# A change to a kernel

A Trainium2 kernel in raw Bass. Each change is traced through the code before it is run; then its result is given, and at the end why.

## The inputs

From the reference program:

~~~python
D_MODEL = 1024
BATCH = 1
SEQ = 256
DEPTH = 2
CONV_WIDTH = 512
CONV_GROUPS = 8
CONV_K = 3
MLA_HEADS = 8
MLA_Q_LORA = 256
MLA_KV_LORA = 128
MLA_NOPE = 64
MLA_ROPE = 32
MLA_V = 64
MLA_QK = MLA_NOPE + MLA_ROPE
ROPE_THETA = 10000.0
DIL_PATTERNS = ((128, 1), (512, 4), (2048, 16))
DIL_GROUPS = len(DIL_PATTERNS)
DIL_HEADS = 8
DIL_HEAD_DIM = 64
DIL_WIDTH = DIL_HEADS * DIL_HEAD_DIM
N_BRANCH = 3
Q_BLOCK = 128
EPS = 1e-6
SPLIT_SIZES = ((CONV_WIDTH,) * 4
               + (MLA_Q_LORA, MLA_KV_LORA, MLA_ROPE, MLA_HEADS * MLA_V)
               + (DIL_GROUPS * DIL_WIDTH,) * 3 + (DIL_WIDTH,)
               + (N_BRANCH * D_MODEL,))
SPLIT_POINTS = tuple(int(v) for v in np.cumsum(SPLIT_SIZES)[:-1])
N_IN = int(sum(SPLIT_SIZES))
DEPTH_2 = 1
CTX_LEN = 256
GRID_W = 64
HEAD_DIM = 64
GQA_HEADS = 8
GQA_KV_HEADS = 2
GQA_GROUP = GQA_HEADS // GQA_KV_HEADS
DIFF_HEADS = 4
DIFF_V_DIM = 2 * HEAD_DIM
MIX_WIDTH = GQA_HEADS * HEAD_DIM + DIFF_HEADS * DIFF_V_DIM
def setup_inputs(seed=0):
    out = dict(first_inputs(seed))
    for name, value in second_inputs(seed + 1).items():
        if name != "x":
            out[name + "_2"] = value
    return out
def setup_inputs(seed=0):
    import zlib
    import numpy as np
    out = dict(_drawn_inputs(seed))
    spreads = {}
    factors = {'conv_b': 3.55,
     'q_a_norm_g': 8.0,
     'kv_a_norm_g': 8.0,
     'mla_q_norm_g': 7.841,
     'mla_k_norm_g': 7.309,
     'dil_q_norm_g': 8.0,
     'dil_k_norm_g': 6.934,
     'g_attn_2': 4.295,
     'gqa_q_norm_2': 8.0,
     'gqa_k_norm_2': 8.0,
     'diff_subln_2': 22.935,
     'b_router_2': 42.808,
     'b_in_2': 52.11,
     'b_out_2': 64.0,
     'g_ffn_2': 7.562}
    for name, (base, spread) in spreads.items():
        noise = np.random.default_rng([zlib.crc32(name.encode()), seed]).standard_normal(out[name].shape)
        drawn = base * np.exp(spread * noise) if base else spread * noise
        out[name] = jnp.asarray(drawn.astype(out[name].dtype))
    for name, factor in factors.items():
        out[name] = (out[name] * factor).astype(out[name].dtype)
    return out
~~~

## The kernel

This version passes the check below. Parts that the changes do not touch are left out, as marked.

~~~python
from contextlib import ExitStack
import concourse.bass as bass
from concourse import mybir
F32 = mybir.dt.float32
F32R = mybir.dt.float32r
I32 = mybir.dt.int32
ALU = mybir.AluOpType
ACT = mybir.ActivationFunctionType
AX = mybir.AxisListType
P = 128
T = 256
TT = T // P
D = 1024
DC = D // P
LAYERS = 2
EPS = 1e-6
W = 512
HALF = 64
MQK, MROPE, MHEADS = 96, 32, 8
GROUPS, DHEADS = 3, 8
NEXP = 32
TOPK = 4
SLOTS = 64
MAXJOBS = 16
MASKED = -1.0e30
LRING = 2
PARTS = 3
RING = 4
# ... lines 29 to 31 left out
COL_BZ, COL_DQ, COL_DK, COL_DV, COL_CZ, COL_GATE = 2464, 2976, 4512, 6048, 7584, 8096
N_IN = 11168
# ... lines 34 to 41 stand in the diff
LATENT += [("mkv", None, (h, t)) for h in range(2) for t in range(TT)]
LONG = [("lora", ())] + [(kind, (g,)) for kind in ("dq", "dk", "dv") for g in range(GROUPS)]
LONG += [("z", (0,)), ("z", (1,))]
for n_, (kind, who) in enumerate(LONG):
# ... lines 46 to 61 left out
NU = len(UNITS)
NT = 28
# ... lines 64 to 67 left out
QUARTER = {u: 4 * i for i, (_, u) in enumerate(SPLIT)}
NQ_PREP, NQ_FILL, NQ_MERGED = QUARTER[PREP], QUARTER[FILL], QUARTER[MERGED]
# ... lines 70 to 79 stand in the diff
         if UNITS[u][0] in ("mq", "mkv") or UNITS[u][2][-1] == 0]
MEAN_OF = {u: i for i, us in enumerate(MEANS) for u in us}
# ... lines 82 to 92 left out
JOBS = [("mla", h) for h in range(0, MHEADS, 2)]
# ... lines 94 to 97 left out
for job in JOBS:
# ... lines 99 to 113 left out
BUNITS = [("ka", 0, (t,)) for t in (2, 3, 0, 1)]
# ... lines 115 to 120 left out
BADA = len(BUNITS)
BUNITS += [("ada", (7, 8, 11, 12)[n], (n,)) for n in range(4)]
BQKV = len(BUNITS)
# ... lines 124 to 145 left out
BBANK = [BANKS - 1 if x[0] == "ada" else u % BANKS for u, x in enumerate(BUNITS)]
# ... lines 147 to 155 left out
assert PARKED % 2 == 0
LAYER_PARAMS = dict(norm_g=DC, b_gate=3 * DC, conv_w=12, conv_b=4, q_a=2, kv_a=1, dil_q=3, dil_k=3,
                    mla_q=MQK, mla_k=MQK)
# ... lines 159 to 165 stand in the diff
        out[name] = (at, n)
        at += n
    return out, at
# ... lines 169 to 174 left out
def build(nc, c_in, xT, ctxT, consts, layer_params, block_params, w_in, w_uq, w_ukv, w_out_a, w_out_b, w_out_c,
          w_o, w_ada, w_qkv, w_o2, e_in, eb_in, e_out, eb_out, out, sizes=None, debug=None):
    PER = sizes or CHAINED
    with ExitStack() as ctx:
        def sb(name, shape, dt=F32):
            return ctx.enter_context(nc.sbuf_tensor(name, shape, dt))
        def sem(name):
            return ctx.enter_context(nc.semaphore(name))
        with ExitStack() as before_block:
            def early(name, shape, dt):
                return before_block.enter_context(nc.sbuf_tensor(name, shape, dt))
# ... lines 186 to 189 left out
        assert 2 * PARTS * 2 * W + DC * T <= (RING - LRING) * TILE
# ... lines 191 to 198 stand in the diff
        x = sb("x", [P, DC, T])
# ... lines 200 to 205 left out
        with ExitStack() as before_space:
            before_space.enter_context(nc.sbuf_tensor("before_latent", [P, LATENT_AT], F32))
            latent_r = before_space.enter_context(nc.sbuf_tensor("latent_r", [P, 2 * MHEADS, T], F32R))
# ... lines 209 to 215 stand in the diff
        conv = upper[:, 6144:7168].rearrange("p (c t) -> p c t", t=T)
        tanh_z = upper[:, 7168:7680]
        square = upper[:, 7680:8192]
        square2 = upper[:, 7168:8192].rearrange("p (a n) -> p a n", a=2)
        top = [0]
# ... lines 221 to 234 left out
        varx, rsx = square[:, 0:T], square[:, T:2 * T]
        stat = take(2, 16)
# ... lines 237 to 242 stand in the diff
        phase0 = top[0]
# ... lines 244 to 246 left out
        dv = take(TT, 3 * W)
# ... lines 248 to 261 left out
        squares_x = merged_x = dv.rearrange("p a b -> p (a b)")[:, 0:DC * T].rearrange("p (c t) -> p c t", t=T)
        normed_x = dkT[:, 0:DC, :]
        assert top[0] <= 20888, top[0]
        top[0] = phase0
# ... lines 266 to 271 left out
        bvarx = take(T)
# ... lines 273 to 278 left out
        sub_diag = hc[:, 4:8, :].rearrange("p c (t n) -> p (c t) n", t=TT)
# ... lines 280 to 286 stand in the diff
        va = take(4, P)
# ... lines 288 to 296 left out
        top[0] = routed
# ... lines 298 to 317 left out
        gate = take(TT, NEXP)
# ... lines 319 to 337 left out
        jt, jt2 = (space[:, jt_at + i * MAXJOBS * 96:jt_at + (i + 1) * MAXJOBS * 96].rearrange("p (a b) -> p a b", b=96)
                   for i in range(2))
        jobe = take(MAXJOBS)
        jobs_ = take(MAXJOBS)
# ... lines 342 to 344 left out
        def c_(name):
            a, n = CP[name]
            return cst[:, a:a + n]
# ... lines 348 to 351 left out
        def b_(name, i=0, n=None):
            a, m = BP[name]
            return bpar[:, a + i:a + i + (n or m)]
        ident = c_("ident")
        bank = [ctx.enter_context(nc.psum_tensor(f"bank{i}", [P, W], F32)) for i in range(BANKS)]
        score = ctx.enter_context(nc.psum_tensor("score", [P, 2 * W], F32))
        flip = ctx.enter_context(nc.psum_tensor("flip", [P, W], F32))
        mixed = ctx.enter_context(nc.psum_tensor("mixed", [P, W], F32))
# ... lines 360 to 364 left out
        c_loaded = sem("c_loaded")
# ... lines 366 to 377 left out
        unit_done = sem("unit_done")
        bank_free = [sem(f"bank_free{i}") for i in range(BANKS + 2)]
        scored = sem("scored")
        score_free = sem("score_free")
# ... lines 382 to 387 stand in the diff
        copied = sem("copied")
# ... lines 389 to 402 left out
        silu_ready = sem("silu_ready")
# ... lines 404 to 460 left out
        x_ready = sem("x_ready")
# ... lines 462 to 468 stand in the diff
            return l * sum(b == BANK[u] for b in BANK) + sum(b == BANK[u] for b in BANK[:u]) + 2
        def done(l, u):
            return (l + 1) * NU + u + 1
# ... lines 472 to 490 left out
            return NN + FIRST_ROUND[j]
# ... lines 492 to 498 stand in the diff
        F_MOE = len(BFLIPS)
        def tok_place(t, q):
            return ((flip[:, :], score[:, 0:W])[t], (score[:, W:2 * W], bank[BBANK[BQKV]][:, :])[t])[q]
# ... lines 502 to 508 left out
        def block_sync(sp):
            sp.wait_ge(mixed_free, MIXED0 + 1)
# ... lines 511 to 532 left out
            def expert(e, m, first=0):
# ... lines 534 to 558 left out
            sp.wait_ge(unit_done, bdone(NBU - 1))
# ... lines 560 to 569 left out
            with sp.If(n_jobs > 0):
                with sp.Fori(0, n_jobs) as i:
                    e = sp.value_load(jobi[0:1, bass.ds(i, 1)], min_val=0, max_val=NEXP - 1)
                    expert(e, i + NEXP)
            for i in range(DC // 2):
# ... lines 575 to 590 stand in the diff
            pe.sem_inc(mused, 4)
            pe.sem_inc(scattered, 1)
            def start(u):
                tl = BUNITS[u][1]
                before = LAYERS * 16 * NT // LRING if tl % RING < LRING else 0
                pe.wait_ge(landed[tl % RING], before + 16 * (tl // RING + 1))
                pe.wait_ge(bank_free[BBANK[u]], bfreed(u) - 1)
            def place(u):
                return bank[BBANK[u]], ring[:, BUNITS[u][1] % RING, :].rearrange("p (c n) -> p c n", c=DC)
            pe.wait_ge(bsquared, 1)
            for c in range(DC):
                ins = pe.matmul(score[:, W:W + T], ones, ctx_squares[:, c, :], start=c == 0, stop=c == DC - 1)
            ins.then_inc(scored, 1)
            def project(u, parts=(0, 1)):
                kind, _, who = BUNITS[u]
                if 0 in parts:
# ... lines 607 to 613 stand in the diff
                t = who[0]
                n = 256 if kind == "ka" else W
# ... lines 616 to 624 left out
                if 1 in parts:
                    ins.then_inc(unit_done, 1)
            def turn(u):
                r = BTURNED.index(u)
                pe.wait_ge(bqn_ready, r + 1)
                pe.wait_ge(flip_free, FLIP0 + BFLIPS.index(("turn", u)) + 1)
# ... lines 631 to 642 left out
            def mixed_out(u, part, chunks=(0, 1)):
                b, w8 = place(u)
# ... lines 645 to 696 left out
            for j in range(NBJ + 1):
# ... lines 698 to 704 left out
                if j == NGQA + 1:
                    for u in range(BADA - 4, BADA):
                        pe.wait_ge(bank_free[BBANK[u]], bfreed(u))
# ... lines 708 to 717 left out
            pe.wait_ge(score_free, score_left(S_SUB))
            for i in range(2 * DIFFS):
                ins = pe.matmul(score[:, i:i + 1], hc[:, i // TT, (i % TT) * P:(i % TT + 1) * P], ones[:, 0:1],
# ... lines 721 to 730 stand in the diff
                for i in range(4 * k, 4 * k + 4):
                    ins = pe.matmul(score[:, i * P:(i + 1) * P], ones, sub_diag[:, i, :], start=True, stop=True)
                ins.then_inc(spread_done, 1)
            def tokens(i):
                pe.wait_ge(bank_free[BBANK[BQKV + i]], bfreed(BQKV + i))
                if i == 0:
                    pe.wait_ge(wr_ready, 1)
                    pe.wait_ge(score_free, score_left(S_SUB + 1))
                    pe.wait_ge(flip_free, FLIP0 + F_MOE + 1)
                    pe.wait_ge(mixed_free, MIXED0 + M_LOGITS + 1)
                if i % 2:
                    pe.wait_ge(tok_squared, i)
                for t in range(TT):
                    for c in (2 * i, 2 * i + 1):
                        at = (c % 4) * P
                        ins = pe.transpose(tok_place(t, c // 4)[:, at:at + P], x[:, c, t * P:(t + 1) * P], ident)
                ins.then_inc(x_turned, 1)
                if i == 2:
                    pe.matmul(base_place[:, 0:NEXP], ones, wr_sum, start=True, stop=True).then_inc(base_done, 1)
# ... lines 750 to 786 left out
            def expert_in(m, hh, biased, here=False, behind=False):
# ... lines 788 to 797 left out
                for j in range(3):
# ... lines 799 to 806 left out
                    if j == 1:
                        pe.wait_ge(onehot_ready, biased)
                        for which in range(2):
                            for blk in range(2):
                                at = which * D + blk * W
# ... lines 812 to 915 left out
        def block_scalar(act):
            def stream_root(n, s):
                act.wait_ge(bvar, n)
                act.activation(brsx, bvarx, ACT.Sqrt).then_inc(broot, 1)
            for s, (dst, which) in enumerate(((h, 0), (hc, 1))):
                stream_root(s + 1, s)
                for c in range(DC):
                    act.wait_ge(bscaled, s * DC + c + 1)
                    act.activation(dst[:, c, :], dst[:, c, :], ACT.Identity,
                                   bias=mod[:, c, which:which + 1]).then_inc(bh_ready, 1)
            def evacuate_block(u):
                kind, _, who = BUNITS[u]
                b = bank[BBANK[u]]
                if kind in ("qa", "ka"):
                    n = BNORMED.index(u)
                    act.wait_ge(unit_done, bdone(u))
# ... lines 932 to 936 left out
                    act.activation(rs, var, ACT.Sqrt).then_inc(brootu, 1)
# ... lines 938 to 946 stand in the diff
                act.wait_ge(flipped, FLIP0 + BFLIPS.index(("turn", u)) + 1)
                v = flip[:, :].rearrange("p (a t) -> p a t", t=P)
                n = 2 if kind == "ka" else 4
                dst = dict(qa=qaT, ka=kaT, qb=qbT, kb=kbT)[kind][:, 0:n, t * P:(t + 1) * P]
# ... lines 951 to 959 left out
            def squares_of_job(j):
                act.wait_ge(mixed_free, MIXED0 + j + 2)
# ... lines 962 to 997 left out
            for i in range(NBU - BQKV):
                act.wait_ge(x_turned, i + 1)
                for t in range(TT):
                    half = tok_place(t, i // 2)[:, (i % 2) * T:(i % 2 + 1) * T]
# ... lines 1002 to 1060 left out
        def block_vector(dve, link, steps, base):
            def to(shape, v, axis=1):
                return v.unsqueeze(axis).broadcast_to(shape)
# ... lines 1064 to 1067 left out
            dve.tensor_reduce(lam[:, 0:2], lamt, AX.X, ALU.add).then_inc(lam_in, 1)
            DONE_ADA = LAYERS * 4 * ADAS
            link(dve.tensor_tensor(mod[:, 0:DONE_ADA, :], mod[:, 0:DONE_ADA, :],
                                   to([P, DONE_ADA, 2], b_("b_ada", 0, DONE_ADA), 2), ALU.add))
            SH1, SC1, GT1, SH2, SC2, GT2 = (DC * i for i in range(6))
            def scaled(dst, src, s):
                link(dve.scalar_tensor_tensor(out=gs[:, 0, :], in0=mod[:, SC1:SC1 + DC, s], scalar=1.0,
                                              in1=b_("g_attn"), op0=ALU.add, op1=ALU.mult))
                dve.wait_ge(scored, SCORE0 + s + 1)
                dve.tensor_scalar(bvarx, score[:, s * W:s * W + T], 1.0 / D, EPS, ALU.mult, ALU.add).then_inc(score_free, 1)
                dve.wait_ge(score_free, SCORE0 + s + 2)
                dve.sem_inc(bvar, 1)
                dve.wait_ge(broot, s + 1)
                link(dve.reciprocal(brsx, brsx))
                for c in range(DC):
                    dve.scalar_tensor_tensor(out=dst[:, c, :], in0=src[:, c, :], scalar=gs[:, 0, c:c + 1], in1=brsx,
# ... lines 1084 to 1087 left out
            def rotate(v, cos, sin):
# ... lines 1089 to 1091 left out
                for hf in range(2):
                    dst, other = (x_.rearrange("p a (ax n) -> p a ax n", ax=2) for x_ in (r1, v))
# ... lines 1094 to 1098 left out
            def evacuate_block(u):
                kind, _, who = BUNITS[u]
# ... lines 1101 to 1109 left out
                if kind in ("qa", "ka"):
# ... lines 1111 to 1118 left out
                    dst = q if kind == "qa" else kdup.rearrange("p a b -> p (a b)")[:, 0:P]
# ... lines 1120 to 1129 left out
                else:
                    dst = q
# ... lines 1132 to 1147 left out
            for j in range(NBJ + 1):
# ... lines 1149 to 1174 left out
                if j > 0:
                    kind, hd, t = BJOBS[j - 1]
                    dve.wait_ge(mixed_done, MIXED0 + j)
                    at = hd // 2 if kind == "gqa" else 4 + hd
                    dve.tensor_copy(mix[:, at, t * P:(t + 1) * P], mixed[:, 0:P]).then_inc(mixed_free, 1)
            dve.wait_ge(scored, SCORE0 + S_SUB + 1)
            dve.tensor_scalar(sub_var, score[:, 0:2 * DIFFS], 1.0 / P, EPS, ALU.mult, ALU.add).then_inc(score_free, 1)
            dve.wait_ge(score_free, SCORE0 + S_SUB + 2)
# ... lines 1183 to 1185 left out
            for k in range(2):
                dve.tensor_tensor(sub_diag[:, 4 * k:4 * k + 4, :], to([P, 4, P], ident),
                                  to([P, 4, P], sub_rs[:, 4 * k:4 * k + 4], 2), ALU.mult).then_inc(diag_ready, 1)
            for k in range(2):
                pair = mix[:, 4 + 2 * k:6 + 2 * k, :].rearrange("p a t -> p (a t)")
                dve.wait_ge(spread_done, k + 1)
                ins = dve.scalar_tensor_tensor(out=pair, in0=pair, scalar=b_("subln"), in1=score[:, k * W:(k + 1) * W],
# ... lines 1193 to 1200 stand in the diff
            dve.tensor_tensor(wr_shift, wr, to(wide, shift, 2), ALU.mult)
            link(dve.scalar_tensor_tensor(out=ffn_gain, in0=mod[:, SC2:SC2 + DC, 0], scalar=1.0, in1=b_("g_ffn"),
# ... lines 1203 to 1207 left out
            dve.tensor_reduce(wr_sum, wr_shift.rearrange("p c e -> p e c"), AX.X, ALU.add).then_inc(wr_ready, 1)
# ... lines 1209 to 1211 left out
            for u in range(BQKV, NBU):
                n, p = BUNITS[u][2]
                dve.wait_ge(unit_done, bdone(u))
# ... lines 1215 to 1265 left out
            def gates_of(hh, e, where):
                for t in range(TT):
                    quarters = selg[:, t, :].rearrange("p (a s) -> p a s", s=SLOTS)
                    dst = quarters[:, 0::3, :] if hh == 0 else quarters[:, 1:3, :]
# ... lines 1270 to 1282 left out
            dve.tensor_scalar(gate_half, gate, 0.5, None, ALU.mult).then_inc(gate_in, 1)
            dve.wait_ge(gate_in, 2)
            masks_of(0)
            dve.wait_ge(mixed_done, MIXED0 + M_GATE + 1)
            dve.tensor_copy(gateT[0:NEXP, :], mixed[0:NEXP, 0:T]).then_inc(mixed_free, 1)
# ... lines 1288 to 1292 left out
            while s < 96:
                dst = cand[:, k % 2, :]
                dve.tensor_copy(dst[:, 0:s], src[:, 0:s])
                link(dve.tensor_tensor(dst[:, s:96], src[:, s:96], src[:, 0:96 - s], ALU.add))
                src, s, k = dst, 2 * s, k + 1
            link(dve.tensor_copy(jobi[:, MAXJOBS:MAXJOBS + 1], src[:, 95:96]))
# ... lines 1299 to 1307 stand in the diff
                dve.wait_ge(glu_done, m + 1)
                dve.tensor_scalar(glu[:, hh, :], score[:, 0:W], GLU_LIMIT, None, ALU.min).then_inc(glu_free, 1)
# ... lines 1310 to 1318 left out
            def expert_rows(m, hh):
                dve.wait_ge(eout_done, m + 1)
                dve.tensor_copy(ys[0:HALF, hh, :], mixed[0:HALF, :])
                dve.tensor_copy(ys[HALF:P, 1 - hh, :], mixed[HALF:P, :]).then_inc(eout_free, 1)
# ... lines 1323 to 1370 left out
            dve.tensor_scalar(bvarx, score[:, 0:T], 1.0 / D, EPS, ALU.mult, ALU.add).then_inc(bvar, 1)
# ... lines 1372 to 1379 left out
        def columns(weights, a, n):
# ... lines 1381 to 1387 stand in the diff
            def slot_free(l, n):
                m = (n - LRING) % NT
                if m == NT - 1:
# ... lines 1391 to 1395 left out
                else:
                    sp.wait_ge(unit_done, done(layer, max(u for u, x_ in enumerate(UNITS) if x_[1] == m)))
                sp.sem_inc(asked, 1)
            def tile(l, n, dst, src):
                slot_free(l, n)
                sp.dma_start(dst, src).then_inc(landed[n % LRING], 16)
            def slot(n):
                return ring[:, n % LRING, :].rearrange("p (c n) -> p c n", c=DC)
            for l in range(LAYERS):
# ... lines 1405 to 1439 left out
                sp.sem_inc(landed[(NT - 1) % LRING], 16)
            if debug == "layers":
                for b in range(BANKS):
                    sp.wait_ge(bank_free[b], LAYERS * PER_BANK + 1)
# ... lines 1444 to 1448 left out
        def _(pe):
            pe.sem_inc(unit_done, NU)
            pe.sem_inc(quarter_used, NUSED)
            def bank_left(l, u):
# ... lines 1453 to 1463 stand in the diff
                    for c in range(2):
                        ins = pe.matmul(b[:, 0:384], cT[:, c, t * P:(t + 1) * P],
                                        w_uq_sb[:, c, half * 384:(half + 1) * 384], start=c == 0, stop=c == 1)
                elif kind == "mkv":
                    half, t = who
# ... lines 1469 to 1539 left out
            def scores(l, j, step):
                pe.wait_ge(score_free, l * NS + FIRST_STEP[j] + step + 2)
                job = JOBS[j]
# ... lines 1543 to 1559 left out
            def values(l, j):
                job = JOBS[j]
# ... lines 1562 to 1565 left out
                for r, blocks in enumerate(ROUNDS[j]):
# ... lines 1567 to 1574 left out
                    for i, (w, c) in enumerate(blocks):
                        half = slice(HALF * w, HALF * w + HALF)
# ... lines 1577 to 1587 left out
                    if r == len(ROUNDS[j]) - 1:
                        ins.then_inc(mixed_done, 1)
                    if r == 0 and j + 1 < NJ and len(STEPS[j + 1]) == 2:
                        scores(l, j + 1, 1)
            def sums(l, pieces):
                for i in pieces:
                    if i == 0:
                        pe.wait_ge(score_free, l * NS + 1)
                    pe.wait_ge(squared, l * 4 + i + 1)
                    for c in (2 * i, 2 * i + 1):
                        ins = pe.matmul(score[:, 0:T], ones, squares_x[:, c, :], start=c == 0, stop=c == DC - 1)
                    if i == 3:
                        ins.then_inc(scored, 1)
            pe.wait_ge(ones_ready, 1)
            sums(0, range(2))
            for l in range(LAYERS):
                sums(l, range(2, 4))
                if l == 0:
                    pe.wait_ge(silu_ready, 1)
# ... lines 1607 to 1616 left out
                        unit(l, u)
                pe.wait_ge(flip_free, l * NTR + NN + 1)
# ... lines 1619 to 1624 stand in the diff
                    if j > 0:
                        values(l, j - 1)
                    while taken[0] < sum(QUARTERS[:j + 1]):
                        fill(l)
                    if j == 0:
# ... lines 1630 to 1638 stand in the diff
                    for q in range(4):
                        quarter(l, u, q)
                        if u == NU - 2 and q == 1:
# ... lines 1642 to 1644 left out
                block_tensor(pe)
        @block.scalar
# ... lines 1647 to 1653 stand in the diff
                act.activation(square[:, 0:width], src, ACT.Square).then_inc(squares, 1)
            def squares_of_both(l, u, width):
                act.wait_ge(squares_used, l * NG + MEAN_OF[u] + 1)
                act.wait_ge(unit_done, done(l, u))
                act.activation(square2[:, 0, 0:width], bank_of(u)[:, 0:width], ACT.Square)
                act.wait_ge(unit_done, done(l, u + 1))
# ... lines 1660 to 1663 left out
            def unflip(l, n):
                kind, _, who = UNITS[NORMED[n]]
# ... lines 1666 to 1673 left out
                elif kind in ("dq", "dk"):
                    g = who[0]
                    dst = (dqT if kind == "dq" else dkT)[:, 4 * g:4 * g + 4, cols]
                    ins = act.activation(dst, v[:, 0:4, :], ACT.Copy,
                                         scale=l_("dil_q" if kind == "dq" else "dil_k", g, 1))
                else:
                    half = who[0]
                    dst = (mqT if kind == "mq" else mkT)[0:MQK, 4 * half:4 * half + 4, cols]
# ... lines 1682 to 1684 left out
            def evacuate(l, u):
                kind, _, who = UNITS[u]
                b = bank_of(u)
# ... lines 1688 to 1696 stand in the diff
                    squares_of(l, u, mc.rearrange("p a b -> p (a b)"), 384)
# ... lines 1698 to 1704 left out
                act.wait_ge(unit_done, done(l, u))
# ... lines 1706 to 1708 left out
                elif kind == "dv":
                    g, t = who
                    act.activation(dv[:, t, g * W:(g + 1) * W], b[:, :], ACT.Copy).then_inc(free_of(u), 1)
                elif kind in ("z", "az"):
                    z = ZUNITS.index(u)
                    if z:
                        act.wait_ge(free_of(ZUNITS[z - 1]), freed(l, ZUNITS[z - 1]))
# ... lines 1716 to 1852 left out
        def _(dve):
            steps = [0]
            base = [0]
            def link(ins):
                steps[0] += 1
                ins.then_inc(chain, 1)
                dve.wait_ge(chain, base[0] + steps[0])
            dve.memset(ones, 1.0).then_inc(ones_ready, 1)
            for s in (score_free, mixed_free, squares_used, *bank_free):
                dve.sem_inc(s, 1)
            link(dve.memset(up[:, :, 0:2], 0.0))
# ... lines 1864 to 1872 stand in the diff
                dve.tensor_scalar(l_("dil_q"), l_("dil_q"), HALF ** -0.5, None, ALU.mult)
# ... lines 1874 to 1896 left out
            def gained_tables():
                dve.wait_ge(bpar_loaded, 32)
                for kind, name in (("qa", "gqa_q"), ("ka", "gqa_k")):
                    cos, sin = gained[kind]
                    g = b_(name)
                    dve.tensor_tensor(cos, c_("cosx").rearrange("p (t n) -> p t n", t=TT),
                                      g.unsqueeze(1).broadcast_to([P, TT, HALF]), ALU.mult)
                    for hf in range(2):
                        dst, src = (x_.rearrange("p t (ax n) -> p t ax n", ax=2)[:, :, :, 16 * hf:16 * hf + 16]
# ... lines 1906 to 1912 left out
            def normalize(l, u):
                kind, _, who = UNITS[u]
# ... lines 1915 to 1918 left out
                if kind == "mkv":
                    half = who[0]
# ... lines 1921 to 1949 left out
                if kind == "lora":
# ... lines 1951 to 1954 left out
                    dve.wait_ge(free_of(u), freed(l, u))
                    dve.sem_inc(qn_ready, 1)
                elif kind in ("dq", "dk"):
                    link(dve.tensor_tensor(heads(q, HALF), heads(b[:, :], HALF),
                                           rs[:, r:r + 8].unsqueeze(2).broadcast_to([P, 8, HALF]), ALU.mult))
                    dve.sem_inc(free_of(u), 1)
                    dve.sem_inc(qn_ready, 1)
                else:
# ... lines 1963 to 1965 left out
                    if kind == "mq":
                        dve.sem_inc(free_of(u), 1)
                    g = l_("mla_q" if kind == "mq" else "mla_k").unsqueeze(1).broadcast_to([P, 4, MQK])
                    link(dve.tensor_tensor(qh, qh, g, ALU.mult))
                    cs = c_("cosm")[:, t * 32:(t + 1) * 32].rearrange("p (a two n) -> p a two n", a=1, two=2)
                    sn = c_("sinm")[:, t * 32:(t + 1) * 32].rearrange("p (a two n) -> p a two n", a=1, two=2)
                    rotate(qh[:, :, HALF:MQK].rearrange("p a (two n) -> p a two n", two=2), cs, sn,
                           MROPE).then_inc(qn_ready, 1)
            def evacuate(l, u):
                kind, _, who = UNITS[u]
                b = bank_of(u)
                free = free_of(u)
                if kind in ("dv", "gate", "ada"):
                    return
                if u in NORMED:
                    normalize(l, u)
                    return
                p = who[0] if kind == "merge" else who[-1]
                pair = slice(2 * p, 2 * p + 2)
                both = heads(b[:, :], T)
                if kind in ("z", "az"):
                    dve.wait_ge(z_tanh, l * len(ZUNITS) + ZUNITS.index(u) + 1)
                else:
                    dve.wait_ge(unit_done, done(l, u))
# ... lines 1990 to 1994 left out
                elif kind == "ax":
                    dve.wait_ge(free_of(u - 2), freed(l, u - 2))
# ... lines 1997 to 2010 left out
                elif kind == "merge":
# ... lines 2012 to 2014 left out
                    dst = total if br == 0 else heads(mtmp, T)
# ... lines 2016 to 2041 left out
            def mask(l, j, step):
                job = JOBS[j]
# ... lines 2044 to 2087 left out
            def gated(l, j):
                job = JOBS[j]
                dve.wait_ge(mixed_done, l * NM + j + 2)
# ... lines 2091 to 2093 left out
                dst = y[:, job[1] // 2, cols]
                dve.scalar_tensor_tensor(out=dst, in0=mixed[:, 0:n], scalar=0.5, in1=dst,
                                         op0=ALU.mult, op1=ALU.mult).then_inc(mixed_free, 1)
            for l in range(LAYERS):
                base[0] = l * PER["layer"] + start
                steps[0] = 0
                layer_now[0] = l
                dve.wait_ge(scored, l * NS + 1)
                dve.tensor_scalar(varx, score[:, 0:T], 1.0 / D, EPS, ALU.mult, ALU.add).then_inc(score_free, 1)
                dve.wait_ge(rsx_ready, l + 1)
                link(dve.reciprocal(rsx, rsx))
                for n in range(4):
                    for c in (2 * n, 2 * n + 1):
# ... lines 2107 to 2116 left out
                for j in range(NJ + 1):
# ... lines 2118 to 2125 left out
                    if j > 0:
# ... lines 2127 to 2134 stand in the diff
                        convolve(l, j - 3)
# ... lines 2136 to 2138 left out
                dve.wait_ge(free_of(FILL - 1), freed(l, FILL - 1))
                dve.wait_ge(free_of(FILL - 2), freed(l, FILL - 2))
# ... lines 2141 to 2149 left out
def constants():
# ... lines 2151 to 2166 left out
    inv = 10000.0 ** (-np.arange(16, dtype=np.float32) / 16)
    axes = np.stack([tok // 64, tok % 64], axis=2)
    ang = axes[:, :, :, None] * inv.astype(np.float32)
# ... lines 2170 to 2178 stand in the diff
    import numpy as np
    def f(name):
# ... lines 2181 to 2236 left out
~~~

## The check

Each version is built for the chip and then run in the instruction-level simulator with its race detector on. The run must end, and the outputs must be finite and agree with the reference within bounds. A version can fail by a data race, a semaphore race, a deadlock, NaN or inf, wrong values, a read of memory that it has not written, or a refusal by the build. The simulator fills memory that was never written with NaN and refuses most reads of bytes that still belong to an earlier tile.

## Change 1, to the kernel above

~~~diff
--- before.py
+++ after.py
@@ -34,8 +34,9 @@
 LORA = 416
 N_QKV = 2304
 ADAS = 4
-ADA_AFTER = {1: 1, 3: 2, 5: 3, 7: 4, 9: 5, 10: 6, 11: 7}
-ADA_LOAD = {2: 1, 4: 2, 6: 3, 8: 4, 10: 5, 12: 6, 13: 7}
+STACK = 2 * ADAS
+ADA_AFTER = {1: 1, 3: 2, 5: 3, 6: 4, 8: 5, 9: 6, 10: 7}
+ADA_LOAD = {2: 1, 4: 2, 6: 3, 8: 4, 9: 5, 11: 6, 12: 7}
 UNITS = [("ada", None, (0,))]
 HEAD = len(UNITS)
 LATENT = [("mq", None, (h, t)) for h in range(2) for t in range(TT)]
@@ -70,10 +71,12 @@
 assert NQ % PARTS == 0
 NUSED = 3 * (NQ - NQ_MERGED + NQ_FILL) // 4
 BANKS = 4
-SHORT = [u for u, x in enumerate(UNITS) if x[0] in ("ada", "mq", "mkv")]
-BANK = [BANKS + (SHORT.index(u) + 1) % 2 if u in SHORT else (u - sum(v < u for v in SHORT)) % BANKS for u in range(NU)]
-PER_BANK = (NU - len(SHORT)) // BANKS
-assert (NU - len(SHORT)) % BANKS == 0 and len(SHORT) % 2 == 0 and NT % LRING == 0
+SHORT = [u for u, x in enumerate(UNITS) if x[0] in ("mq", "mkv")]
+ROWS = [u for u, x in enumerate(UNITS) if x[0] == "ada"]
+BANK = [BANKS + (SHORT.index(u) + 1) % 2 if u in SHORT else BANKS + 2 if u in ROWS else
+        (u - sum(v < u for v in SHORT + ROWS)) % BANKS for u in range(NU)]
+PER_BANK = (NU - len(SHORT + ROWS)) // BANKS
+assert (NU - len(SHORT + ROWS)) % BANKS == 0 and len(SHORT) % 2 == 0 and NT % LRING == 0
 NORMED = [u for u, x in enumerate(UNITS) if x[0] in ("lora", "dq", "mq", "mkv", "dk")]
 NN = len(NORMED)
 MEANS = [[u] if UNITS[u][0] in ("mq", "mkv") else [u, u + 1] for u in NORMED
@@ -159,7 +162,7 @@
 BLOCK_PARAMS = dict(b_ada=48, g_attn=DC, g_ffn=DC, g_final=DC, subln=1, gqa_q=HALF,
                     gqa_k=HALF, lam=4 * HALF, b_router=NEXP, w_router=DC * NEXP, slide=7 * 16 + P, low=DC)
 CONSTS = dict(ident=P, cosm=2 * 32, sinm=2 * 32, mask=384, dist=GROUPS * 384, iota=2 * P,
-              cosx=2 * 64, sinx=2 * 64, before=P, pick=2, expert=3 * NEXP, start=3 * NEXP, job=MAXJOBS)
+              cosx=2 * 64, sinx=2 * 64, before=P, pick=2 * STACK, expert=3 * NEXP, start=3, job=MAXJOBS)
 def places(widths):
     at, out = 0, {}
     for name, n in widths.items():
@@ -191,8 +194,9 @@
         ring = sb("ring", [P, MRING, TILE])
         cst = sb("cst", [P, NCP])
         ones = sb("ones", [P, P])[:]
-        cvec = sb("cvec", [P, DC, 2])
-        silu = sb("silu", [P, DC, 32])
+        SILU_AT = 2 * STACK - 2
+        silu = sb("silu", [P, DC * 32 + SILU_AT])
+        silu_cols = silu[:, SILU_AT:SILU_AT + DC * 32].rearrange("p (c n) -> p c n", n=32)[:, :, 0:2]
         mod = sb("mod", [P, 48, 2])
         par = sb("par", [P, LAYERS * NLP])
         layer_now = [0]
@@ -209,7 +213,7 @@
         space = sb("space", [P, 20888])
         upper = ring[:, RING:MRING, :].rearrange("p s n -> p (s n)")
         gates = upper[:, 0:3 * DC * T].rearrange("p (c t) -> p c t", t=T)
-        modrow = upper[:, 0:4 * W].rearrange("p (a n) -> p a n", n=W)
+        modrow = upper[:, 0:T]
         w_uq_sb = upper[:, 4 * W:4 * W + 2 * 768].rearrange("p (c n) -> p c n", c=2)
         w_ukv_sb = upper[:, 4 * W + 2 * 768:4 * W + 2 * 768 + D]
         ada_sb = upper[:, 4608:4608 + DC * T].rearrange("p (c n) -> p c n", c=DC)
@@ -237,6 +241,7 @@
         pair_probs = take(3 * 768)
         probs = pair_probs[:, 0:2 * 1024].rearrange("p (a n) -> p a n", a=2)
         turned = take(2, W)
+        cvec = turned[:, 0, 0:2 * DC].rearrange("p (c b) -> p c b", b=2)
         rope = probs[:, 0, :].rearrange("p (a n) -> p a n", a=2)
         mc = probs[:, 0, P:P + 4 * MQK].rearrange("p (a n) -> p a n", a=4)
         cT = probs[:, 1, 0:3 * T].rearrange("p (a n) -> p a n", a=3)
@@ -280,7 +285,7 @@
         top_qa = top[0]
         qaT = take(4, T)
         kaT = take(2, 2 * T)
-        bmodrow = space[:, top_qa:top[0]].rearrange("p (a n) -> p a n", n=W)
+        bmodrow = space[:, top_qa:top_qa + W]
         qbT = take(4, T)
         kbT = take(4, 2 * T)
         ctx_squares = kbT.rearrange("p a t -> p (a t)").rearrange("p (c t) -> p c t", t=T)
@@ -382,6 +387,7 @@
         flipped = sem("flipped")
         flip_free = sem("flip_free")
         mixed_done = sem("mixed_done")
+        rows_ready = sem("rows_ready")
         mixed_free = sem("mixed_free")
         squares = sem("squares")
         squares_used = sem("squares_used")
@@ -462,7 +468,7 @@
         final_ready = sem("final_ready")
         block = ctx.enter_context(nc.Block())
         def bank_of(u):
-            return bank[BANK[u]] if BANK[u] < BANKS else (mixed, score[:, W:2 * W])[BANK[u] - BANKS]
+            return bank[BANK[u]] if BANK[u] < BANKS else (mixed, score[:, W:2 * W], score[:, T:2 * T])[BANK[u] - BANKS]
         def free_of(u):
             return bank_free[BANK[u]]
         def freed(l, u):
@@ -492,7 +498,8 @@
         def bdone(u):
             return (LAYERS + 1) * NU + u + 1
         def bfreed(u):
-            return LAYERS * PER_BANK + sum(b == BBANK[u] for b in BBANK[:u]) + 2
+            return LAYERS * PER_BANK + sum(b == BBANK[u] for v, b in enumerate(BBANK[:u])
+                                           if not BADA <= v < BQKV - 1) + 2
         SCORE0, FLIP0, MIXED0 = LAYERS * NS, LAYERS * NTR, LAYERS * NM
         S_JOBS, S_SUB = 2, 2 + NBJ
         S_FINAL = S_SUB + 1
@@ -575,16 +582,19 @@
                 sp.wait_ge(final_ready, i + 1)
                 sp.dma_start(out[:, 2 * i:2 * i + 2, :], h[:, 2 * i:2 * i + 2, :]).then_inc(stored, 16)
             sp.wait_ge(stored, 16 * (DC // 2))
-        def ada_rows(pe, b, w8, parts):
+        def ada_rows(pe, b, w8, parts, place, places_all):
             for k in parts:
                 for g in range(4):
                     c = 4 * k + g
-                    ins = pe.matmul(b[32 * g:32 * g + 32, :], silu[:, c, :], w8[:, c, :], start=k == 0, stop=k == 1,
+                    at = 32 * c + SILU_AT - 2 * place
+                    ins = pe.matmul(b[32 * g:32 * g + 32, :], silu[:, at:at + 32], w8[:, c, :],
+                                    start=place == 0 and k == 0, stop=place == places_all - 1 and k == 1,
                                     tile_position=(0, 32 * g))
             return ins
-        def pick(pe, rows_, at):
-            for m in range(4):
-                ins = pe.matmul(mixed[:, at + 2 * m:at + 2 * m + 2], rows_[:, m * P:(m + 1) * P], c_("pick"),
+        def pick(pe, rows_, places_all):
+            n = 2 * places_all
+            for m in range(rows_.shape[1] // P):
+                ins = pe.matmul(mixed[:, m * n:(m + 1) * n], rows_[:, m * P:(m + 1) * P], c_("pick")[:, 0:n],
                                 start=True, stop=True)
             return ins
         def block_tensor(pe):
@@ -607,7 +617,7 @@
                     start(u)
                 b, w8 = place(u)
                 if kind == "ada":
-                    ins = ada_rows(pe, b, w8, parts)
+                    ins = ada_rows(pe, b, w8, parts, who[0], 4)
                     if 1 in parts:
                         ins.then_inc(unit_done, 1)
                     return
@@ -721,10 +731,8 @@
                                 start=True, stop=True)
             ins.then_inc(scored, 1)
             pe.wait_ge(mixed_free, MIXED0 + M_ADA + 1)
-            for n in range(4):
-                pe.wait_ge(bank_free[BBANK[BADA + n]], bfreed(BADA + n))
-                ins = pick(pe, bmodrow[:, n, :], 8 * n)
-            ins.then_inc(mixed_done, 1)
+            pe.wait_ge(bank_free[BBANK[BQKV - 1]], bfreed(BQKV - 1))
+            pick(pe, bmodrow, 4).then_inc(mixed_done, 1)
             pe.wait_ge(score_free, score_left(S_SUB + 1))
             for k in range(2):
                 pe.wait_ge(diag_ready, k + 1)
@@ -938,9 +946,9 @@
                 elif kind == "vb":
                     act.wait_ge(unit_done, bdone(u))
                     act.activation(vb[:, who[0], :], b[:, :], ACT.Copy).then_inc(bank_free[BBANK[u]], 1)
-                elif kind == "ada":
+                elif kind == "ada" and u == BQKV - 1:
                     act.wait_ge(unit_done, bdone(u))
-                    act.activation(bmodrow[:, who[0], :], b[:, :], ACT.Copy).then_inc(bank_free[BBANK[u]], 1)
+                    act.activation(bmodrow, b[:, :], ACT.Copy).then_inc(bank_free[BBANK[u]], 1)
             def unturn(u):
                 kind, _, who = BUNITS[u]
                 t = who[0]
@@ -1193,8 +1201,10 @@
                                                op0=ALU.mult, op1=ALU.mult)
             ins.then_inc(mix_ready, 1)
             dve.wait_ge(mixed_done, MIXED0 + M_ADA + 1)
-            dve.tensor_tensor(mod[:, DONE_ADA:48, :], mixed[:, 0:32].rearrange("p (c b) -> p c b", b=2),
-                              to([P, 16, 2], b_("b_ada", DONE_ADA, 16), 2), ALU.add).then_inc(mixed_free, 1)
+            dve.tensor_tensor(mod[:, DONE_ADA:48, :].rearrange("p (s m) b -> p s m b", m=4),
+                              mixed[:, 0:32].rearrange("p (m s b) -> p s m b", m=4, b=2),
+                              to([P, 4, 4, 2], b_("b_ada", DONE_ADA, 16).rearrange("p (s m) -> p s m", m=4), 3),
+                              ALU.add).then_inc(mixed_free, 1)
             dve.wait_ge(mixed_free, MIXED0 + M_ADA + 2)
             wr = b_("w_router").rearrange("p (c e) -> p c e", c=DC)
             wide, shift = [P, DC, NEXP], mod[:, SH2:SH2 + DC, 0]
@@ -1299,9 +1309,12 @@
             link(dve.tensor_tensor(cand0, cand0, src, ALU.mult))
             jshape = [P, MAXJOBS, 96]
             link(dve.tensor_tensor(jt, to(jshape, cand0), to(jshape, c_("job"), 2), ALU.is_equal))
-            for name, dst in (("expert", jobe), ("start", jobs_)):
-                link(dve.tensor_tensor(jt2, jt, to(jshape, c_(name)), ALU.mult))
-                link(dve.tensor_reduce(dst, jt2, AX.X, ALU.add))
+            link(dve.tensor_tensor(jt2, jt, to(jshape, c_("expert")), ALU.mult))
+            link(dve.tensor_reduce(jobe, jt2, AX.X, ALU.add))
+            by_third = "p j (b e) -> p j b e"
+            link(dve.tensor_tensor(jt2.rearrange(by_third, b=3), jt.rearrange(by_third, b=3),
+                                   to([P, MAXJOBS, 3, NEXP], to([P, MAXJOBS, 3], c_("start")), 3), ALU.mult))
+            link(dve.tensor_reduce(jobs_, jt2, AX.X, ALU.add))
             link(dve.tensor_copy(jobi[:, 0:MAXJOBS], jobe))
             dve.sem_inc(table_ready, 1)
             def activate(m, hh):
@@ -1381,7 +1394,7 @@
             return weights[:, a:a + n].rearrange("(c p) n -> p c n", p=P)
         @block.sync
         def _(sp):
-            sp.dma_start(cvec[:].rearrange("p c b -> p (c b)"), c_in).then_inc(c_loaded, 16)
+            sp.dma_start(turned[:, 0, 0:2 * DC], c_in).then_inc(c_loaded, 16)
             for half in range(2):
                 sp.dma_start(x[:, 4 * half:4 * half + 4, :], xT[:, 4 * half:4 * half + 4, :]).then_inc(x_loaded[half], 16)
             sp.dma_start(par[:, :], layer_params.rearrange("p a n -> p (a n)")).then_inc(par_loaded, 16)
@@ -1453,11 +1466,12 @@
                 pe.wait_ge(free_of(u), freed(l, u) - 1)
             def unit(l, u):
                 kind, tl, who = UNITS[u]
-                bank_left(l, u)
                 b = bank_of(u)
+                if kind != "ada":
+                    bank_left(l, u)
                 if kind == "ada":
                     pe.wait_ge(ada_landed, l * (32 * ADAS) + 16 * (who[0] + 1))
-                    ins = ada_rows(pe, b[:, 0:T], ada_sb, (0, 1))
+                    ins = ada_rows(pe, b, ada_sb, (0, 1), who[0], STACK)
                 elif kind == "mq":
                     half, t = who
                     pe.wait_ge(uq_loaded, l * 32 + 32)
@@ -1619,6 +1633,7 @@
                 taken[0] = 0
                 last = max(u for u in range(PREP) if BANK[u] == BANKS + 1)
                 pe.wait_ge(free_of(last), freed(l, last))
+                pe.wait_ge(rows_ready, l + 1)
                 for j in range(NJ + 1):
                     if j < NJ:
                         scores(l, j, 0)
@@ -1630,9 +1645,7 @@
                         last = max(u for u in range(PREP) if BANK[u] == BANKS)
                         pe.wait_ge(free_of(last), freed(l, last))
                         pe.wait_ge(mixed_free, l * NM + 1)
-                        for n in range(ADAS):
-                            ins = pick(pe, modrow[:, n, :], 8 * n)
-                        ins.then_inc(mixed_done, 1)
+                        pick(pe, modrow, STACK).then_inc(mixed_done, 1)
                 for u in range(FILL, MERGED):
                     unit(l, u)
                 for u in range(MERGED, NU, 2):
@@ -1647,7 +1660,7 @@
         def _(act):
             act.wait_ge(c_loaded, 16)
             act.sem_inc(flip_free, 1)
-            act.activation(tanh_z[:, 0:2 * DC], cvec[:].rearrange("p c b -> p (c b)"), ACT.Tanh,
+            act.activation(tanh_z[:, 0:2 * DC], turned[:, 0, 0:2 * DC], ACT.Tanh,
                            scale=0.5).then_inc(ctanh, 1)
             def squares_of(l, u, src, width):
                 act.wait_ge(squares_used, l * NG + MEAN_OF[u] + 1)
@@ -1688,9 +1701,9 @@
                 if kind in ("merge", "out", "ac", "ax", "ab"):
                     return
                 if kind == "ada":
-                    act.wait_ge(unit_done, done(l, u))
-                    half = slice(T * (who[0] % 2), T * (who[0] % 2) + T)
-                    act.activation(modrow[:, who[0] // 2, half], b[:, 0:T], ACT.Copy).then_inc(free_of(u), 1)
+                    if who[0] == STACK - 1:
+                        act.wait_ge(unit_done, done(l, u))
+                        act.activation(modrow, b, ACT.Copy).then_inc(rows_ready, 1)
                     return
                 if kind == "mkv":
                     act.wait_ge(copied, l * 4 + [x for x in range(NU) if UNITS[x][0] == "mkv"].index(u) + 1)
@@ -1864,9 +1877,9 @@
             link(dve.memset(var, 1.0))
             link(dve.memset(silu[:], 0.0))
             dve.wait_ge(ctanh, 1)
-            link(dve.scalar_tensor_tensor(out=silu[:, :, 0:2], in0=tanh_z[:, 0:2 * DC].rearrange("p (c b) -> p c b", b=2),
-                                          scalar=1.0, in1=cvec[:], op0=ALU.add, op1=ALU.mult))
-            dve.tensor_scalar(silu[:, :, 0:2], silu[:, :, 0:2], 0.5, None, ALU.mult).then_inc(silu_ready, 1)
+            link(dve.scalar_tensor_tensor(out=silu_cols, in0=tanh_z[:, 0:2 * DC].rearrange("p (c b) -> p c b", b=2),
+                                          scalar=1.0, in1=cvec, op0=ALU.add, op1=ALU.mult))
+            dve.tensor_scalar(silu_cols, silu_cols, 0.5, None, ALU.mult).then_inc(silu_ready, 1)
             dve.wait_ge(par_loaded, 16)
             for l in range(LAYERS):
                 layer_now[0] = l
@@ -2127,8 +2140,9 @@
                         gated(l, j - 1)
                     else:
                         dve.wait_ge(mixed_done, l * NM + 1)
-                        dve.tensor_copy(mod[:, bass.ds(l * 4 * ADAS, 4 * ADAS), :],
-                                        mixed[:, 0:8 * ADAS].rearrange("p (c b) -> p c b", b=2)).then_inc(mixed_free, 1)
+                        dve.tensor_copy(mod[:, l * 4 * ADAS:(l + 1) * 4 * ADAS, :].rearrange("p (s m) b -> p s m b", m=2),
+                                        mixed[:, 0:8 * ADAS].rearrange("p (m s b) -> p s m b", m=2, b=2)
+                                        ).then_inc(mixed_free, 1)
                     if j in (7, 10):
                         low_branch(l, 0 if j == 7 else 1, 1 if j == 7 else 0)
                     if j in (3, 4):
@@ -2170,9 +2184,9 @@
     out["cosx"] = np.stack([np.cos(ang), np.cos(ang)], axis=3)
     out["sinx"] = np.stack([-np.sin(ang), np.sin(ang)], axis=3)
     out["before"] = (p[:, None] < p[None, :])
-    out["pick"] = p[:, None] % 32 == np.arange(2)[None, :]
+    out["pick"] = p[:, None] % 32 == np.arange(2 * STACK)[None, :]
     out["expert"] = np.broadcast_to(np.tile(np.arange(NEXP), 3), (P, 96))
-    out["start"] = np.broadcast_to(np.repeat(np.arange(1, 4) * SLOTS, NEXP), (P, 96))
+    out["start"] = np.broadcast_to(np.arange(1, 4) * SLOTS, (P, 3))
     out["job"] = np.broadcast_to(np.arange(1, MAXJOBS + 1), (P, MAXJOBS))
     return np.concatenate([out[k].reshape(P, -1).astype(np.float32) for k in CONSTS], axis=1)
 def arrange(inputs):
~~~

### Trace

1. Hunks in order.
 - `ADA_AFTER`, `ADA_LOAD` move the row units; `STACK = 8`.
 - `SHORT` loses ada; `ROWS` gets index `BANKS + 2` = 6.
 - `pick` widens to 16 columns; `start` shrinks to 3.
 - `silu` becomes flat, 270 columns; `cvec` moves into `turned`.
 - `modrow` becomes `upper[:, 0:T]`; `bmodrow` becomes W columns at `top_qa`.
 - `rows_ready` is new; `bank_of` gives `score[:, T:2 * T]` for index 6; `bfreed` skips three block ada units.
 - `ada_rows` and `pick` accumulate places. The block pick, its ACT copy and its DVE add change.
 - The job table is multiplied in thirds. The c DMA, `unit`, the PE waits, ACT evacuation, the silu writes, the mod copy and the constants follow.

2. Does any silu window catch a neighbouring chunk? Values sit at 32c+14 and 32c+15. The window starts at 32c+14-2s. For c=0, s=0 it is 14..45, values at offsets 0,1. For c=3, s=4 it is 102..133, values 110,111 at offsets 8,9. For c=7, s=7 it is 224..255, values 238,239 at offsets 14,15. The highest end is 224+14+32 = 270, the width. The next values at 32c+46 are excluded, the previous ones at 32c-18 too. The memset fills the rest. Closed.

3. Do the sums land in the right modulation columns? Row 32g+2s+b holds place s. `pick` has `p % 32 == j` for j=2s+b and adds the four groups. In a layer `rows_.shape[1] // P` = 2, n=16, so column 16m+2s+b. The read `"p (m s b) -> p s m b"` sends it to chunk 2s+m: s=0 gives 0,1; s=3 gives 6,7; s=7 gives 14,15. In the block n=8, m runs to 4, and chunk 4s+m ends at 15. The bias view gives the same (s m) order. Both use 32 columns. Values agree.

4. Do the flags hold over places? Place 0, k=0 starts each of four quadrants, and later places accumulate. The Trainium skill's PSUM page says `first_mm` clears bits over the bank and written quadrants; each g writes its own quadrant, so the groups do not clear one another. A `sums` start in `score[:, 0:T]` would clear them, but `sums(l, range(2, 4))` precedes the units, and the next layer's sums start with the last out units. Closed for the printed order.

5. Block bank 3: do skipped releases upset `bfreed`? With n earlier uses, all four ada units give n+2 and `start` waits for n+1. Only `BQKV - 1` is released, reaching n+2. Later units count that one only. The pick waits for `bfreed(BQKV - 1)`, after the copy. The counts agree.

6. Job table: `start` [P,3] becomes [P,16,3], then [P,16,3,32]; the three thirds of 96 multiply by 64, 128, 192, as the repeated constant did. Four links before, four after. Closed.

7. Who writes `cvec` before its reads? The DMA fills `turned[:, 0, 0:16]`, ACT waits `c_loaded`, and DVE waits `ctanh`, which follows. Normalised units that reuse `turned` depend on DVE work after silu. The constants change by +14 and -93 columns, so space shrinks.

8. Does anything index `bank_free` with 6? The list has `range(BANKS + 2)`, indices 0 to 5. PE skips `bank_left` for ada, and ACT does not take `free_of` there. DVE `evacuate` has `free = free_of(u)` ahead of `if kind in ("dv", "gate", "ada"): return`. A DVE call with an ada unit would be an index error while building. The calling loops in lines 2107 to 2125 are left out, so this stays possible, not shown.

9. Is `modrow` read in order? ACT waits for the last unit (who 7), copies and raises `rows_ready`; PE waits `l + 1` before scores overwrite the bank and before the pick. The next layer's place 0 follows that. Closed.

10. Who else uses the bank of `score[:, T:2 * T]`? It is columns 256..511, the same 2 KiB bank as `score[:, 0:T]`. DVE reads the latter at layer start: `dve.wait_ge(scored, l * NS + 1)`, then `tensor_scalar(varx, score[:, 0:T], ...)` with `score_free`. PE raises `scored` on the last sum and goes on to unit 0, which is ada, ahead of `HEAD`. Previously `SHORT.index(0) + 1` gave index 5, `score[:, W:2 * W]`, another bank.

11. What holds PE back now? For unit 0 the printed waits are `silu_ready` at l=0 and `ada_landed` for l*128+16. DVE raises `silu_ready` before it reads the sums; the ada DMA is not shown to follow that read. `bank_left` is gone, and no printed wait on `score_free` comes before `scores`, which waits l*NS+FIRST_STEP+2. At l=1 `silu_ready` is not taken at all. Lines 1607 to 1616 are left out, and the old placement gave them no need for this wait.

12. Would disjoint columns save it? The PSUM page says two engines on one bank and quadrant collide even at disjoint columns, without arbitration, a TensorE write against a VectorE read included. The matmuls cover all four quadrants and DVE reads 128 partitions. They can meet directly after `scored`.

13. Weighing: the row arithmetic, block counts and handoff close. The bank sharing at the head of each layer is open on every printed line; the index error hangs on an unseen caller. The forecast is an unordered PSUM bank access between the first ada matmuls and the DVE variance read, with doubt left by the omitted PE lines.

Verdict before the run: it fails with a data race (chance of passing: 36 in 100).

### Result

The version was refused by the build.

~~~text
IndexError: list index out of range
  line 1865, in build: @block.vector
  line 2129, in _: evacuate(l, u)
  line 1990, in evacuate: free = free_of(u)
  line 473, in free_of: return bank_free[BANK[u]]
~~~

## Trying a fix

Step 8 found this fault: `evacuate` reaches `free_of(u)` with an ada unit, whose index 6 exceeds `range(BANKS + 2)`. The early return must precede that lookup. The read left open by steps 10 to 12 also needs a wait before place 0.

~~~diff
--- before.py
+++ after.py
@@ -1471,4 +1471,6 @@
                     bank_left(l, u)
                 if kind == "ada":
+                    if who[0] == 0:
+                        pe.wait_ge(score_free, l * NS + 2)
                     pe.wait_ge(ada_landed, l * (32 * ADAS) + 16 * (who[0] + 1))
                     ins = ada_rows(pe, b, ada_sb, (0, 1), who[0], STACK)
@@ -1988,7 +1990,7 @@
                 kind, _, who = UNITS[u]
                 b = bank_of(u)
-                free = free_of(u)
                 if kind in ("dv", "gate", "ada"):
                     return
+                free = free_of(u)
                 if u in NORMED:
                     normalize(l, u)
~~~

Ada units now return before the lookup, and `free` is still set for every kind that uses it. The variance read raises `score_free` to l*NS+2, so place 0 starts after it; that read needs only the sums already issued, so no cycle shows. The remaining risk is a reuse of `turned`, `modrow` or the score bank in omitted lines. The printed handoffs favour a pass. Chance of passing: 77 in 100.

The patched version passed the check.

The run confirms that the build error is gone and that both edits together pass the check; the patched version was not run on a chip. Moving the lookup below the return cures the fault; "must precede" is too strict, since a longer `bank_free` would remove the index error too. "also needs a wait" guesses at left-out lines 1607 to 1616, and no run tested that wait alone. "needs only the sums" is false: earlier vector work precedes it too.

## Why change 1 failed

The rule comes from Python and the message: a list can be indexed only within its length, and a lookup made while the kernel is built is evaluated even if its value is never used. In the passing kernel before the change the same order was harmless, because ada units were in `SHORT` and had index 4 or 5.

On a chip. The build refuses this version, so no program exists and nothing reaches a chip.

The trace in hindsight. Step 8 found the exact place, then called the caller unseen and left the fault "possible". The printed return answers that: a tuple naming "ada" in the vector engine's `evacuate` is evidence that this function is meant to be handed ada units and to drop them. Taken with the lookup above it, that was strong evidence of a build error.

Step 13 then ranked the race first, though a build error comes before any simulated access. The forecast should have followed step 8.

The second suspected fault, in steps 10 to 12, was never run without the added wait. Lines 1607 to 1616 are left out, so it stays unconfirmed. The patched version keeps the shared bank and orders place 0 after the variance read by `pe.wait_ge(score_free, l * NS + 2)`; its pass does not show that this wait was needed. The silu, pick and block-count arithmetic of steps 2, 3 and 5 recounts correctly. Step 1 is wrong that `pick` accumulates places: each of its matmuls has `start=True, stop=True`, and only `ada_rows` accumulates. Step 11 is wrong that no printed wait on `score_free` comes before `scores`: `sums` waits for `l * NS + 1`, but that count is reached before the variance read, so it does not order place 0 after that read.

To carry over. When a change adds a new bank index, check every list indexed by it, and in each function see whether the lookup stands before the early return for that kind. A kind named in an early return is evidence that the function is called with it.
